# First feed-forward block: the four left-half "all" token sums moved from the vector engine to GpSimd, with new semaphores and a changed count on the shared one

A Trainium2 kernel in raw Bass, reviewed for correctness before it was run.

## The reference

~~~python
import math
import jax, jax.numpy as jnp
from jax import lax
import numpy as np
D_MODEL = 1024
BATCH = 1
SEQ = 512
DEPTH = 2
HEAD_DIM = 64
N_DIFF = 4
DIFF_V = 2 * HEAD_DIM
N_FOX = 8
N_SB = 8
N_BRANCH = 3
D_FF = 2816
Q_BLOCK = 128
EPS = 1e-6
SUBLN_EPS = 1e-5
A_QK = N_DIFF * 2 * HEAD_DIM
W_A = N_DIFF * DIFF_V
W_B = N_FOX * HEAD_DIM
W_C = N_SB * HEAD_DIM
IN_SIZES = (A_QK, A_QK, W_A, W_B, W_B, W_B, N_FOX, W_C, W_C, W_C, N_BRANCH * D_MODEL)
N_IN = 9 * 512 + N_FOX + N_BRANCH * D_MODEL
kernel_name = "hybrid_diff_fox_stickbreak_macaron"
def _rmsnorm(x, g, eps=EPS):
    x32 = x.astype(jnp.float32)
    y = x32 * lax.rsqrt(jnp.mean(x32 * x32, axis=-1, keepdims=True) + eps)
    return (y * g.astype(jnp.float32)).astype(x.dtype)
def _swiglu(x, w1, w3, w2):
    return (jax.nn.silu(x @ w1) * (x @ w3)) @ w2
def _alibi_slopes(n_heads):
    return jnp.asarray([2.0 ** (-8.0 * (h + 1) / n_heads) for h in range(n_heads)], jnp.float32)
def _sweep(block_fn, seq):
    out = lax.map(block_fn, jnp.arange(seq // Q_BLOCK))
    nb, b, h, qb, e = out.shape
    return out.transpose(1, 0, 3, 2, 4).reshape(b, nb * qb, h * e)
def _diff_attention(q, k, v, lq1, lk1, lq2, lk2, subln_g, lam_init):
    b, s = q.shape[:2]
    q = q.reshape(b, s, N_DIFF, 2, HEAD_DIM)
    k = k.reshape(b, s, N_DIFF, 2, HEAD_DIM)
    v = v.reshape(b, s, N_DIFF, DIFF_V)
    f32 = jnp.float32
    lam = (jnp.exp(jnp.sum(lq1.astype(f32) * lk1.astype(f32)))
           - jnp.exp(jnp.sum(lq2.astype(f32) * lk2.astype(f32))) + lam_init)
    slopes = _alibi_slopes(N_DIFF)[:, None, None, None]
    scale = 1.0 / math.sqrt(HEAD_DIM)
    key_pos = jnp.arange(s)
    def block(i):
        qb = lax.dynamic_slice_in_dim(q, i * Q_BLOCK, Q_BLOCK, axis=1)
        dist = (i * Q_BLOCK + jnp.arange(Q_BLOCK))[:, None] - key_pos[None, :]
        logits = (jnp.einsum('bqhcd,bkhcd->bhcqk', qb, k).astype(f32) * scale
                  - slopes * dist.astype(f32))
        logits = jnp.where(dist >= 0, logits, -jnp.inf)
        p = jax.nn.softmax(logits, axis=-1)
        attn = p[:, :, 0] - lam * p[:, :, 1]
        return jnp.einsum('bhqk,bkhe->bhqe', attn.astype(v.dtype), v)
    o = _sweep(block, s).reshape(b, s, N_DIFF, DIFF_V)
    o = _rmsnorm(o, subln_g, SUBLN_EPS) * (1.0 - lam_init)
    return o.reshape(b, s, W_A)
def _forgetting_attention(q, k, v, f_logit, f_bias):
    b, s = q.shape[:2]
    q = q.reshape(b, s, N_FOX, HEAD_DIM)
    k = k.reshape(b, s, N_FOX, HEAD_DIM)
    v = v.reshape(b, s, N_FOX, HEAD_DIM)
    f32 = jnp.float32
    log_f = jax.nn.log_sigmoid(f_logit.astype(f32) + f_bias.astype(f32))
    c = jnp.cumsum(log_f, axis=1).transpose(0, 2, 1)
    scale = 1.0 / math.sqrt(HEAD_DIM)
    key_pos = jnp.arange(s)
    def block(i):
        qb = lax.dynamic_slice_in_dim(q, i * Q_BLOCK, Q_BLOCK, axis=1)
        cq = lax.dynamic_slice_in_dim(c, i * Q_BLOCK, Q_BLOCK, axis=2)
        dist = (i * Q_BLOCK + jnp.arange(Q_BLOCK))[:, None] - key_pos[None, :]
        logits = (jnp.einsum('bqhd,bkhd->bhqk', qb, k).astype(f32) * scale
                  + cq[..., :, None] - c[..., None, :])
        logits = jnp.where(dist >= 0, logits, -jnp.inf)
        p = jax.nn.softmax(logits, axis=-1)
        return jnp.einsum('bhqk,bkhe->bhqe', p.astype(v.dtype), v)
    return _sweep(block, s)
def _stick_breaking_attention(q, k, v):
    b, s = q.shape[:2]
    q = q.reshape(b, s, N_SB, HEAD_DIM)
    k = k.reshape(b, s, N_SB, HEAD_DIM)
    v = v.reshape(b, s, N_SB, HEAD_DIM)
    f32 = jnp.float32
    scale = 1.0 / math.sqrt(HEAD_DIM)
    key_pos = jnp.arange(s)
    def block(i):
        qb = lax.dynamic_slice_in_dim(q, i * Q_BLOCK, Q_BLOCK, axis=1)
        dist = (i * Q_BLOCK + jnp.arange(Q_BLOCK))[:, None] - key_pos[None, :]
        strict = dist > 0
        z = jnp.einsum('bqhd,bkhd->bhqk', qb, k).astype(f32) * scale
        log_keep = jnp.where(strict, jax.nn.log_sigmoid(-z), 0.0)
        later = lax.cumsum(log_keep, axis=3, reverse=True) - log_keep
        w = jnp.where(strict, jnp.exp(jax.nn.log_sigmoid(z) + later), 0.0)
        return jnp.einsum('bhqk,bkhe->bhqe', w.astype(v.dtype), v)
    return _sweep(block, s)
def setup_inputs(seed: int = 0) -> dict:
    key = jax.random.key(seed)
    ks = jax.random.split(key, 24)
    f32 = jnp.float32
    def nrm(k, shape, fan_in):
        return jax.random.normal(k, shape, f32) * fan_in ** -0.5
    def gain(k, shape):
        return 1.0 + 0.05 * jax.random.normal(k, shape, f32)
    return {
        "x": jax.random.normal(ks[0], (BATCH, SEQ, D_MODEL), f32),
        "ffn1_norm": gain(ks[1], (DEPTH, D_MODEL)),
        "ffn1_w1": nrm(ks[2], (DEPTH, D_MODEL, D_FF), D_MODEL),
        "ffn1_w3": nrm(ks[3], (DEPTH, D_MODEL, D_FF), D_MODEL),
        "ffn1_w2": nrm(ks[4], (DEPTH, D_FF, D_MODEL), D_FF),
        "mix_norm": gain(ks[5], (DEPTH, D_MODEL)),
        "w_in": nrm(ks[6], (DEPTH, D_MODEL, N_IN), D_MODEL),
        "forget_bias": jax.random.uniform(ks[7], (DEPTH, N_FOX), f32, 1.0, 4.0),
        "diff_lq1": 0.1 * jax.random.normal(ks[8], (DEPTH, HEAD_DIM), f32),
        "diff_lk1": 0.1 * jax.random.normal(ks[9], (DEPTH, HEAD_DIM), f32),
        "diff_lq2": 0.1 * jax.random.normal(ks[10], (DEPTH, HEAD_DIM), f32),
        "diff_lk2": 0.1 * jax.random.normal(ks[11], (DEPTH, HEAD_DIM), f32),
        "diff_subln": gain(ks[12], (DEPTH, DIFF_V)),
        "proj_a": nrm(ks[13], (DEPTH, W_A, D_MODEL), W_A),
        "proj_b": nrm(ks[14], (DEPTH, W_B, D_MODEL), W_B),
        "proj_c": nrm(ks[15], (DEPTH, W_C, D_MODEL), W_C),
        "w_out": nrm(ks[16], (DEPTH, D_MODEL, D_MODEL), D_MODEL),
        "ffn2_norm": gain(ks[17], (DEPTH, D_MODEL)),
        "ffn2_w1": nrm(ks[18], (DEPTH, D_MODEL, D_FF), D_MODEL),
        "ffn2_w3": nrm(ks[19], (DEPTH, D_MODEL, D_FF), D_MODEL),
        "ffn2_w2": nrm(ks[20], (DEPTH, D_FF, D_MODEL), D_FF),
        "final_norm": gain(ks[21], (D_MODEL,)),
    }
def reference(x, ffn1_norm, ffn1_w1, ffn1_w3, ffn1_w2, mix_norm, w_in, forget_bias,
              diff_lq1, diff_lk1, diff_lq2, diff_lk2, diff_subln, proj_a, proj_b, proj_c,
              w_out, ffn2_norm, ffn2_w1, ffn2_w3, ffn2_w2, final_norm):
    split_idx = np.cumsum(IN_SIZES)[:-1].tolist()
    h = x
    b, s, _ = x.shape
    for l in range(DEPTH):
        h = h + 0.5 * _swiglu(_rmsnorm(h, ffn1_norm[l]), ffn1_w1[l], ffn1_w3[l], ffn1_w2[l])
        u = _rmsnorm(h, mix_norm[l])
        z = u @ w_in[l]
        (a_q, a_k, a_v, b_q, b_k, b_v, b_f, c_q, c_k, c_v, g) = jnp.split(z, split_idx, axis=-1)
        lam_init = 0.8 - 0.6 * math.exp(-0.3 * l)
        o_a = _diff_attention(a_q, a_k, a_v, diff_lq1[l], diff_lk1[l], diff_lq2[l],
                              diff_lk2[l], diff_subln[l], lam_init)
        o_b = _forgetting_attention(b_q, b_k, b_v, b_f, forget_bias[l])
        o_c = _stick_breaking_attention(c_q, c_k, c_v)
        gates = jax.nn.sigmoid(g.reshape(b, s, N_BRANCH, D_MODEL))
        m = (gates[:, :, 0] * (o_a @ proj_a[l])
             + gates[:, :, 1] * (o_b @ proj_b[l])
             + gates[:, :, 2] * (o_c @ proj_c[l]))
        h = h + m @ w_out[l]
        h = h + 0.5 * _swiglu(_rmsnorm(h, ffn2_norm[l]), ffn2_w1[l], ffn2_w3[l], ffn2_w2[l])
    return _rmsnorm(h, final_norm)
_drawn_inputs = setup_inputs
def setup_inputs(seed=0):
    import zlib
    import numpy as np
    out = dict(_drawn_inputs(seed))
    spreads = {}
    factors = {'diff_lq1': 3.531, 'diff_lk2': 3.203}
    for name, (base, spread) in spreads.items():
        noise = np.random.default_rng([zlib.crc32(name.encode()), seed]).standard_normal(out[name].shape)
        drawn = base * np.exp(spread * noise) if base else spread * noise
        out[name] = __import__('jax').numpy.asarray(drawn.astype(out[name].dtype))
    for name, factor in factors.items():
        out[name] = (out[name] * factor).astype(out[name].dtype)
    return out
~~~

## The kernel before

This version passed the check below.

Parts that the change does not touch are left out, as marked.

~~~python
from contextlib import ExitStack, contextmanager
import math
import numpy as np
import concourse.bass as bass
from concourse import mybir
F32 = mybir.dt.float32
F32R = mybir.dt.float32r
BF16 = mybir.dt.bfloat16
F16 = mybir.dt.float16
ACT = mybir.ActivationFunctionType
ALU = mybir.AluOpType
AX_X = mybir.AxisListType.X
P = 128
D_MODEL, SEQ, DEPTH, D_FF = 1024, 512, 2, 2816
HEAD = 64
N_DIFF, N_FOX, N_SB = 4, 8, 8
EPS, SUBLN_EPS = 1e-6, 1e-5
ND = D_MODEL // P
NF = D_FF // P
NQ = SEQ // P
NT = 4
SCALE = 1.0 / math.sqrt(HEAD)
LN_EXP = "natural_log_exp_and_others"
NEG = -1.0e30
FAR = 3.0e38
UNIT = 8
SLOTS = 3
QK_TILES = 18
RAWS = SLOTS + 1
UP_UNITS = 2 * NF
W2_UNITS = 3
DOWN_UNITS = W2_UNITS * ND
PAIR_UNITS = 2 * W2_UNITS
FFN_UNITS = UP_UNITS + DOWN_UNITS
HEAD_UNITS = 9
TAIL_UNITS = 9
MIXER_UNITS = HEAD_UNITS * NT + TAIL_UNITS * ND // 2 + ND
LAYER_UNITS = 2 * FFN_UNITS + MIXER_UNITS
N_UNITS = DEPTH * LAYER_UNITS
PLAIN = 3
HALF = SEQ // 2
PIECES = 7
assert UP_UNITS % RAWS == 0 and 2 * PLAIN % SLOTS == 0 and MIXER_UNITS % SLOTS == 2
Q_OFF = [P * (NQ * (NQ + 1) - (i + 1) * (i + 2)) // 2 for i in range(NQ)]
K_OFF = [P * (j * NQ - j * (j - 1) // 2) for j in range(NQ)]
TRI = P * NQ * (NQ + 1) // 2
PT_OFF, PT_SIZE = K_OFF, TRI
V_COLS = 3 * 2 * SEQ
GAINS = 3 * DEPTH + 1
P_GAIN = 0
P_SUBLN = P_GAIN + GAINS * ND
P_FB = P_SUBLN + DEPTH
P_WF = P_FB + DEPTH
P_LAM = P_WF + DEPTH * ND * N_FOX
P_END = P_LAM + 4 * DEPTH
C_IDENT, C_ONES, C_SEL = 0, P, 2 * P
C_MASK = C_SEL + N_FOX + N_DIFF
C_EPS = C_MASK + 4
C_END = C_EPS + 2
R_CAUSAL, R_BEFORE, R_ONES, ROUNDED = 0, 1, 2, 3
MASK_ZEROS = P + 2
TAIL_ORDER = (1, 2, 0)
LATE = tuple(range(PLAIN, NF, 2))
GROUPS = (LATE[:4], LATE[4:8])
PLAIN_DOWN = (0, 1, *range(2, NF - 2, 2), *LATE[8:-1], NF - 2, NF - 1)
N_PLAIN = len(PLAIN_DOWN)
FIRST_PLACE = 3 * UNIT // 4
LAST_SLOT = 3
LAST_PLACES = (6, 0, 1, 2, 3, 0, 1)
LAST_RIGHT = 2
LEFT_FIRST, LEFT_AHEAD = 4, 5
assert N_PLAIN + 2 * 4 == NF and 2 * N_PLAIN == 3 * UNIT + 4
LANDINGS = tuple(DEPTH * (2 * (UP_UNITS // RAWS + DOWN_UNITS // RAWS) + HEAD_UNITS * NT // SLOTS + TAIL_UNITS // SLOTS
                              + (TAIL_UNITS * (ND // 2 - 1) + RAWS - 1 - k) // RAWS + (ND + SLOTS - 1 - k) // SLOTS)
                 for k in range(SLOTS))
ALIBI_L, ALIBI_R = 4 * N_FOX, 5 * N_FOX
STORES = (0, 2, 4, 6, 8)
ROW_BANKS = (3, 0, 1, 5)
IDLE_PRODUCTS = 14
# ... lines 80 to 87 left out
class Counts:
# ... lines 89 to 95 left out
    def value(self, sem, ahead=0):
        if self.base[sem] is None:
            self.base[sem] = self.eng.snap(self.reg[sem])
        return self.base[sem] + (self.more[sem] + ahead)
# ... lines 100 to 106 left out
    def fold(self):
        for s, n in self.more.items():
            if n:
                self.eng.reg_add(self.reg[s], self.reg[s], n)
            self.more[s] = 0
            self.base[s] = None
    def read(self):
        for s in self.reg:
            self.base[s] = None
    @contextmanager
    def turns(self, first, last):
# ... lines 118 to 123 left out
def trunk(nc, x, stream, params, const, const_r, const_b, out):
    ctx = ExitStack()
    with ctx:
        def sb(name, cols, dt=F32):
            return ctx.enter_context(nc.sbuf_tensor(name, [P, cols], dt))
        def sb_two(name, cols):
            with nc.sbuf_tensor(name + "_whole", [P, cols], F32) as values:
                pass
            return values, sb(name, cols, F32R)
        O_HI, O_LO = 0, 3 * NT * SEQ
        QK = 2 * O_LO
        PT_HI = QK + QK_TILES * SEQ
        PT_LO = PT_HI + PT_SIZE
        AREA = PT_LO + PT_SIZE + 2 * P
        assert AREA >= NF * 2 * SEQ
        M_HI, M_LO, SPARE = QK, QK + ND * SEQ, QK + 2 * ND * SEQ
# ... lines 140 to 157 left out
        before_b, causal_w = masks[:, 0:NQ * P], masks[:, MASK_ZEROS:]
        par = sb("par", P_END)
        lam = sb("lam", 16)
        stat = sb("stat", 24)
# ... lines 162 to 189 left out
        FIRST, SECOND_LATE, BOTH_LATE = range(3)
# ... lines 191 to 194 left out
        ACROSS, TURNED, ALL = range(3)
        SUMS_AT = (NF - 1) * 2 * SEQ
        def token_sum(which, k, tail=False):
# ... lines 198 to 207 left out
            return parts
        def whole(which, k, tail=False):
            m = which * 4 + k
            at = 8 * 2 * SEQ + m * HALF
# ... lines 212 to 214 left out
        DIFF, SCALED, SECOND, OWN, LAST = range(5)
        DOWN = 2
# ... lines 217 to 222 left out
        def hidden_sum(which, k):
# ... lines 224 to 226 left out
            if which == DIFF:
                return v_area[:, at:at + HALF], v_area[:, 4 * HALF + at:4 * HALF + at + HALF]
            if which == OWN:
                return v_area[:, 8 * HALF + at:8 * HALF + at + HALF], u_lo[:, last_two:last_two + HALF]
            return u_hi[:, last_two:last_two + HALF], area[:, NF * 2 * SEQ + at:NF * 2 * SEQ + at + HALF]
        def hidden_sum_whole(which, k):
# ... lines 233 to 235 left out
            if which == DIFF:
                return v_area_whole[:, 4 * HALF + at:4 * HALF + at + HALF]
            if which == OWN:
                return u_lo_whole[:, last_two:last_two + HALF]
            return area_whole[:, NF * 2 * SEQ + at:NF * 2 * SEQ + at + HALF]
# ... lines 241 to 246 left out
        def banks(s):
            return 3 * s, 3 * s + 1, 3 * s + 2
        def h_half(d, right):
            return h[:, d * SEQ + right * HALF:d * SEQ + right * HALF + HALF]
        def piece(w, k):
# ... lines 252 to 261 left out
        def piece_source(n, units, tail=False):
            if n == 2:
                return third_place(tail)
            which, part = ((0, 0), (1, 0), None, (0, 1), (0, 0), (0, 1), (1, 1))[n]
            return raw_piece(units[which], part)
        TURNS = (3, 6, 0, 1, 2, 7, 4, 5)
# ... lines 268 to 287 left out
        acc_hi, acc_lo = (w[:, (PIECES - 1) * SEQ:PIECES * SEQ] for w in (w_hi, w_lo))
        forget_rest, key_sums = (v_area_whole[:, k * SEQ:(k + 1) * SEQ] for k in range(2))
        SQ = tile(5)
        def row_bank(a, b):
            return ROW_BANKS[a + 2 * b]
        def row_result(a, b):
            at = ND * HALF + (2 * a + b) * SEQ
            return scratch[:, at:at + SEQ]
        mean_log, row_rstd = stat[:, 0:2], stat[:, 2:4]
        def token_side(right):
            return slice(right * HALF, (right + 1) * HALF)
        o_sq_hi, o_sq_lo = val(0, 0), val(0, 1)
        ps = ctx.enter_context(nc.psum_tensor("ps", [P, 8, SEQ], F32))
        AUX, OB, SB0 = 2, 3, 4
        def slot(w, k, b=0):
            return w[:, (k * UNIT + b) * P:(k * UNIT + b + 1) * P]
        def sem(name):
            return ctx.enter_context(nc.semaphore(name))
        x_landed = [sem(f"x_landed{k}") for k in range(4)]
        warm_set = sem("warm_set")
        cst_landed = sem("cst_landed")
        par_landed = sem("par_landed")
        small_landed = sem("small_landed")
        const_set = sem("const_set")
        zeros_set = sem("zeros_set")
        landed = [sem(f"landed{k}") for k in range(RAWS)]
        sum_set = sem("sum_set")
        snap_set = sem("snap_set")
        w_hi_set = sem("w_hi_set")
        w_set = sem("w_set")
        unit_done = sem("unit_done")
        vec_done = sem("vec_done")
        act_done = sem("act_done")
        pads_set = sem("pads_set")
        h_set = sem("h_set")
        sq_set = sem("sq_set")
        acc_set = sem("acc_set")
        acc_hi_set = sem("acc_hi_set")
        acc_lo_set = sem("acc_lo_set")
        u_hi_set = sem("u_hi_set")
        u_set = sem("u_set")
        ms_set = sem("ms_set")
        rstd_set = sem("rstd_set")
        gate_in = sem("gate_in")
        gate_out = sem("gate_out")
        hid_set = sem("hid_set")
        g_hi_set = sem("g_hi_set")
        g_set = sem("g_set")
        g_part_set = sem("g_part_set")
        first_half_set = sem("first_half_set")
        lam_in = sem("lam_in")
        lam_mm = sem("lam_mm")
        lam_out = sem("lam_out")
        wf_hi_set = sem("wf_hi_set")
        wf_set = sem("wf_set")
# ... lines 343 to 471 left out
                base = layer * LAYER_UNITS
                up_loads(base, (0, 1, 2))
                down_loads(base + UP_UNITS)
                loads(base, FFN_UNITS, HEAD_UNITS * NT + TAIL_UNITS - SLOTS)
                tail_loads(base + (FFN_UNITS + HEAD_UNITS * NT + TAIL_UNITS))
                end = base + (FFN_UNITS + MIXER_UNITS)
                load_next(end + 2, 2)
                load_next(end, 0)
                load_next(end + 1, 1)
                up_loads(end, (2, 0, 1))
                down_loads(end + UP_UNITS, layer == DEPTH - 1)
            for first, end in zip(STORES, STORES[1:]):
                at = slice(first * HALF, end * HALF)
                sp.wait_ge(y_set, end)
                sp.dma_start(out[:, at], scratch[:, at]).then_inc(stored, 16)
            for a in range(2):
                for b in range(2):
                    sp.wait_ge(y_set if b else y_rows_set, ND + a + 1 if b else a + 1)
                    at = slice(ND * HALF + (2 * a + b) * SEQ, ND * HALF + (2 * a + b + 1) * SEQ)
                    sp.dma_start(out[:, at], row_result(a, b)).then_inc(stored, 16)
            sp.wait_ge(stored, 16 * (len(STORES) - 1 + 4))
            for k in range(SLOTS):
                sp.wait_ge(landed[k], 16 * LANDINGS[k])
        @block.gpsimd
        def _(pool):
            pool.memset(area[:, 0:SEQ].bitcast(F32), 0.0).then_inc(warm_set, 1)
            pool.memset(masks[:, P:MASK_ZEROS + (NQ - 1) * P], 0.0).then_inc(zeros_set, 1)
            for layer in range(DEPTH):
                pool.wait_ge(forget_mm, layer + 1)
                pool.memset(q_rest(2, 0)[half(1), :].bitcast(F32), 0.0).then_inc(pads_set, 1)
                pool.wait_ge(pads_set, 2 * layer + 1)
                pool.memset(q_rest(2, 1)[half(0), :].bitcast(F32), 0.0).then_inc(pads_set, 1)
        @block.tensor
        def _(pe):
            c = Counts(pe, [acc_lo_set, g_part_set, snap_set, w_set, u_set, acc_set, rstd_set, hid_set, g_set, h_set, wf_set, staged,
                            rows_set, qk_set, v_set, max_set, prob_set, pt_set, o_sq, o_rstd, o_norm,
                            o_whole_set, o_set, tail_read, m_set, pads_set])
            def three(dst, hi, lo, x_hi, x_lo, start, stop, **kw):
                pe.matmul(dst, hi, x_hi, start=start, stop=False, **kw)
                pe.matmul(dst, hi, x_lo, start=False, stop=False, **kw)
                return pe.matmul(dst, lo, x_hi, start=False, stop=stop, **kw)
            def u(k):
                return u_hi[:, k * SEQ:(k + 1) * SEQ], u_lo[:, k * SEQ:(k + 1) * SEQ]
            def u_unit(bank, k, part=(0, UNIT), first=False):
                if part[0] == 0:
                    pe.wait_ge(w_set, c.next(w_set))
                for b in range(*part):
                    if first:
                        pe.wait_ge(u_set, c.next(u_set))
                    last = three(ps[:, bank, :], slot(w_hi, k, b), slot(w_lo, k, b), *u(b),
                                 start=b == 0, stop=b == UNIT - 1)
                return last
            def whole_sum_of_squares():
                pe.wait_ge(acc_set, c.next(acc_set, ND))
                pe.matmul(ps[:, 7, :], ones, acc, start=True, stop=True).then_inc(ms_set, 1)
            def sum_of_squares():
# ... lines 528 to 530 left out
                pe.matmul(ps[:, 7, :], ones_r[:], acc_lo, start=False, stop=True).then_inc(ms_set, 1)
            def product(n, dst, x, start, at_place=None):
                pe.wait_ge(w_set, c.next(w_set))
                for k in range(4):
                    at = (n if at_place is None else at_place) * SEQ + k * P
                    last = three(dst, w_hi[:, at:at + P], w_lo[:, at:at + P], *x(k), start=start and k == 0,
                                 stop=k == 3, skip_group_check=True)
# ... lines 538 to 569 left out
            def down_pair(n):
# ... lines 571 to 589 left out
                pieces_set()
                product(2, sums, lambda k: hidden_sum(OWN, k), False, place(2))
                pieces_set()
                product(3, first[:, left], lambda k: hidden_half(1, k, 0), False, place(3))
# ... lines 594 to 597 left out
                pieces_set()
                product(6, second[:, left], lambda k: hidden_sum(LAST, k), False, place(6))
                pe.wait_ge(snap_set, c.next(snap_set))
                plain_down(LAST_SLOT, of, False)
# ... lines 602 to 607 left out
            def last_down_pair():
# ... lines 609 to 627 left out
                pe.wait_ge(snap_set, c.next(snap_set))
                product(2, sums, lambda k: hidden_sum(OWN, k), False, LAST_PLACES[2])
                product(3, first[:, left], lambda k: hidden_half(1, k, 0), False, LAST_PLACES[3])
                pe.wait_ge(snap_set, c.next(snap_set, 2))
                product(4, sums, lambda k: hidden_sum(SECOND, k), False, LAST_PLACES[4])
                c.skip(w_set)
                product(5, first[:, right], lambda k: hidden_half(1, k, 1), False, LAST_PLACES[5])
                product(6, second[:, left], lambda k: hidden_sum(LAST, k), False, LAST_PLACES[6])
                blocks = [(k, b) for k in (2, LAST_SLOT) for b in range(4 if k == LAST_SLOT else UNIT)]
                for k, b in blocks:
# ... lines 638 to 835 left out
            FIRST_BANKS = (0, 5, 6)
# ... lines 837 to 860 left out
            def branch_product(k0, b0, of, n, k):
# ... lines 862 to 869 left out
                if b == UNIT - 1 or k == NT - 1:
                    last.then_inc(unit_done if b == UNIT - 1 else proj_mm, 1)
            def branch_products(k0, b0, of, waits=None):
                for n in range(len(TAIL_ORDER)):
                    if waits:
# ... lines 875 to 929 left out
        def times(gain):
            return par[:, bass.ds(gain, 1)]
        wf_bank = area[:, PT_HI:PT_HI + ND * P]
        def neg_max(buf, i):
# ... lines 934 to 942 left out
        def wf_source(layer, k):
            at = P_WF + layer * (ND * N_FOX) + k * N_FOX
            return par[:, bass.ds(at, N_FOX)].unsqueeze(1).broadcast_to([P, HEAD // N_FOX, N_FOX])
        def wf_part(k, part):
            at = k * P + part * HEAD
# ... lines 948 to 960 left out
        def _(act):
            act.dma_start(par[:], params).then_inc(par_landed, 16)
            act.preload_act_table_set(LN_EXP)
            c = Counts(act, [acc_set, sum_set, *landed, unit_done, act_done, h_set, ms_set, gate_in, hid_set, forget_in,
                             staged, turned, score_set, max_set, probs_turned, o_mm, o_ms,
                             o_whole_set, o_norm, tail_read, m_mid])
            def hi(dst, src):
                return act.activation(dst, src, ACT.Copy)
            def split(k, after=1, raw=None, blocks=UNIT):
                raw = k if raw is None else raw
                if after:
                    act.wait_ge(unit_done, c.next(unit_done, after))
# ... lines 973 to 988 left out
                act.activation(u_lo_whole[:, bass.ds(at, n)], h[:, bass.ds(at, n)], ACT.Copy, scale=times(gain)
                               ).then_inc(gained_set, 1)
            def squares_hi():
                act.wait_ge(acc_set, c.next(acc_set, ND))
                hi(acc_hi, acc).then_inc(acc_hi_set, 1)
            def norm(first=False):
                if not first:
                    act.preload_act_table_set(LN_EXP)
                act.wait_ge(ms_set, c.next(ms_set))
                act.activation(rstd[:], ps[:, 7, :], ACT.Ln, bias=cst[:, C_EPS:C_EPS + 1],
                               scale=1.0 / D_MODEL).then_inc(act_done, 1)
                act.wait_ge(act_done, c.next(act_done))
                act.activation(rstd[:], rstd[:], ACT.Exp, scale=-0.5).then_inc(rstd_set, 1)
            def silu(t):
                act.wait_ge(gate_in, c.next(gate_in))
                act.activation(t, t, ACT.Silu).then_inc(gate_out, 1)
            def hidden_hi(at):
                act.wait_ge(hid_set, c.next(hid_set))
                hi(area[:, bass.ds(at, SEQ)], area_whole[:, bass.ds(at + SEQ, SEQ)]).then_inc(g_hi_set, 1)
            def scaled(k, gain, tail=False):
                act.activation(whole(SCALED, k, tail), h_half(k, 1), ACT.Copy, scale=times(gain)).then_inc(u_hi_set, 1)
            def across_hi(k, tail=False):
                act.wait_ge(sum_set, c.next(sum_set))
                hi(token_sum(ACROSS, k, tail)[0], whole(DIFF, k, tail)).then_inc(u_hi_set, 1)
            def turned_sum_hi(k, tail=False):
                act.wait_ge(sum_set, c.next(sum_set, 1 if k else 5))
                hi(token_sum(TURNED, k, tail)[0], whole(OWN, k, tail)).then_inc(u_hi_set, 1)
            def all_sum_hi(k, tail=False):
                act.wait_ge(sum_set, c.next(sum_set))
                hi(token_sum(ALL, k, tail)[0], whole(LAST, k, tail)).then_inc(u_hi_set, 1)
            def second_hi(k, tail=False):
                hi(token_half(k, 1)[0], whole(SECOND, k, tail)).then_inc(u_hi_set, 1)
            def product_done():
                act.wait_ge(unit_done, c.next(unit_done))
            def piece_hi(n, units, tail=False, at_place=None):
                if n == 0:
                    for k in units:
                        act.wait_ge(landed[k], c.next(landed[k], 16))
                elif n in (1, 2, 5):
                    act.wait_ge(sum_set, c.next(sum_set, 2 if n == 1 else 1))
                hi(piece(w_hi, n if at_place is None else at_place), piece_source(n, units, tail)).then_inc(w_hi_set, 1)
            def snap(s, n, of=None):
                to = (gate_half(s, 0), up_half(s, 0), gate_half(s, 1), up_half(s, 1))[n]
                act.activation(to, half_bank((of or banks(s))[2 if n == 1 else 0]), ACT.Copy).then_inc(snap_set, 1)
            def pair_hi(s, at, first=False, early=False):
                product_done()
                snap(s, 0)
                if first:
                    piece_hi(5, raws(1))
                    piece_hi(6, raws(1))
                piece_hi(0, raws(s))
                if not first:
                    silu(gate_tile(1 - s))
                product_done()
                snap(s, 1)
                product_done()
                snap(s, 2)
# ... lines 1046 to 1070 left out
            def last_pair_hi(s, at):
# ... lines 1072 to 1092 left out
                for k in range(4):
                    hidden_sum_hi(OWN, k)
            def down_hi(n, at, gain, final, to_mixer):
                s, last = n % 2, n == ND // 2 - 1
# ... lines 1097 to 1106 left out
                else:
                    for k in range(4):
                        hidden_sum_hi(LAST, k)
                product_done()
                down_piece(1)
# ... lines 1112 to 1144 left out
            def ffn(gain, final=False, first=False, to_mixer=False):
                own = gain - ND
                scaled(0, own)
                scaled(1, own + 1)
                scaled(2, own + 2)
                scaled(3, own + 3)
                if first:
                    c.skip(acc_set, ND)
                else:
                    squares_hi()
                if first:
                    split(0, raw=3)
                across_hi(0)
                across_hi(1)
                across_hi(2)
                across_hi(3)
                if not first:
                    split(0, raw=3)
                turned_sum_hi(0)
                turned_sum_hi(1)
                turned_sum_hi(2)
                turned_sum_hi(3)
                if first:
                    split(1, raw=0)
                norm(first)
                if first:
                    act.wait_ge(lam_mm, 1)
                    act.activation(lam[:, 4:8], ps[:, 6, 0:2 * DEPTH], ACT.Exp).then_inc(lam_out, 1)
                act.preload_act_table(ACT.Silu)
                all_sum_hi(0)
                silu(plain_tile(0))
                if not first:
                    split(1, raw=0)
                all_sum_hi(1)
                all_sum_hi(2)
                all_sum_hi(3)
                hidden_hi(0)
                split(2, raw=1)
                silu(plain_tile(1))
                product_done()
                piece_hi(0, raws(1))
                piece_hi(1, raws(1))
                hidden_hi(2 * SEQ)
                product_done()
                piece_hi(2, raws(1))
                piece_hi(3, raws(1))
                silu(plain_tile(2))
                product_done()
                piece_hi(4, raws(1))
                second_hi(0)
                second_hi(1)
                second_hi(2)
                second_hi(3)
                pair_hi(0, PLAIN * (2 * SEQ), first=True, early=first)
                with c.turns(0, (NF - PLAIN - 3) // 2) as i:
                    at = i * (4 * SEQ) + (PLAIN + 1) * (2 * SEQ)
                    pair_hi(1, at)
                    pair_hi(0, at + 2 * SEQ)
                pair_hi(1, (NF - 2) * (2 * SEQ))
                last_pair_hi(0, (NF - 1) * (2 * SEQ))
                c.fold()
                for n in range(ND // 2):
                    down_hi(n, 2 * n * SEQ, gain + 2 * n, final, to_mixer)
# ... lines 1208 to 1377 left out
            def mixer(layer, gain):
# ... lines 1379 to 1489 left out
                for k in range(4):
                    all_sum_hi(k, True)
                split(2)
                nxt = tail_raws(1, 0)
# ... lines 1494 to 1515 left out
            act.wait_ge(x_landed[0], 16)
            u_part(0, P_GAIN)
            u_part(SEQ, P_GAIN + 1)
            act.wait_ge(landed[0], c.next(landed[0], 16))
            hi(w_hi[:, 0:SEQ], w_raw[:, 0:SEQ]).then_inc(w_hi_set, 1)
            hi(w_hi[:, SEQ:2 * SEQ], w_raw[:, SEQ:2 * SEQ]).then_inc(w_hi_set, 1)
            for k in range(1, 4):
                act.wait_ge(x_landed[k], 16)
                u_part(2 * k * SEQ, P_GAIN + 2 * k)
                u_part((2 * k + 1) * SEQ, P_GAIN + 2 * k + 1)
            act.wait_ge(landed[1], c.next(landed[1], 16))
            for at in (UNIT * P, UNIT * P + SEQ):
# ... lines 1528 to 1544 left out
            for layer in range(DEPTH):
                ffn(layer * (3 * ND) + (P_GAIN + ND), first=layer == 0, to_mixer=True)
                mixer(layer, layer * (3 * ND) + (P_GAIN + 2 * ND))
                ffn(layer * (3 * ND) + (P_GAIN + 3 * ND), layer == DEPTH - 1)
            end = (ND - 1) * SEQ
            def last_square(right):
# ... lines 1551 to 1553 left out
            def last_gained(right):
                gained(end + right * HALF, HALF, P_GAIN + 3 * DEPTH * ND + ND - 1)
            def root(to, between, mean, n):
                act.wait_ge(last_ms, n)
# ... lines 1558 to 1573 left out
        def _(dve):
# ... lines 1575 to 1579 left out
            def lo(dst, src, hi_part):
                return dve.tensor_tensor(dst, src, hi_part.bitcast(F32), ALU.subtract)
            def split(k, raw=None, blocks=UNIT):
                dve.wait_ge(w_hi_set, c.next(w_hi_set))
                at = slice(k * UNIT * P, (k * UNIT + blocks) * P)
                raw = k if raw is None else raw
                lo(w_lo[:, at], w_raw[:, raw * UNIT * P:(raw * UNIT + blocks) * P], w_hi[:, at]).then_inc(w_set, 1)
                c.skip(w_set)
# ... lines 1588 to 1628 left out
            def across(k, gain, tail=False):
                dve.wait_ge(u_hi_set, c.next(u_hi_set))
                dve.scalar_tensor_tensor(whole(DIFF, k, tail), h_half(k, 0), times(gain), whole(SCALED, k, tail),
                                         ALU.mult, ALU.subtract).then_inc(sum_set, 1)
                c.skip(sum_set)
            def second(k, gain, tail=False):
                dve.scalar_tensor_tensor(whole(SECOND, k, tail), h_half(k + 4, 1), times(gain), whole(SCALED, k, tail),
                                         ALU.mult, ALU.add).then_inc(sum_set, 1)
                c.skip(sum_set)
            def turned_sum(k, gain, tail=False):
                dve.wait_ge(sum_set, c.peek(sum_set, -3))
                dve.scalar_tensor_tensor(whole(OWN, k, tail), h_half(k, 0), times(gain), whole(SECOND, k, tail),
                                         ALU.mult, ALU.subtract).then_inc(sum_set, 1)
                c.skip(sum_set)
            def all_sum(k, gain, tail=False):
                dve.wait_ge(sum_set, c.peek(sum_set, -3))
                dve.scalar_tensor_tensor(whole(LAST, k, tail), h_half(k + 4, 0), times(gain), whole(OWN, k, tail),
                                         ALU.mult, ALU.add).then_inc(sum_set, 1)
                c.skip(sum_set)
            def sum_lo(parts, which, k, tail=False):
                dve.wait_ge(u_hi_set, c.next(u_hi_set))
                lo(parts[1], whole(which, k, tail), parts[0]).then_inc(u_set, 1)
            def piece_lo(n, units, tail=False, at_place=None):
                dve.wait_ge(w_hi_set, c.next(w_hi_set))
                to = n if at_place is None else at_place
                lo(piece(w_lo, to), piece_source(n, units, tail), piece(w_hi, to)).then_inc(w_set, 1)
                c.skip(w_set)
# ... lines 1656 to 1729 left out
            def hidden_own(k):
                dve.wait_ge(sum_set, c.peek(sum_set, -3))
                dve.tensor_tensor(hidden_sum_whole(OWN, k), hidden_whole(0, k, 0), hidden_sum_whole(SECOND, k),
                                  ALU.subtract).then_inc(sum_set, 1)
                c.skip(sum_set)
            def hidden_all(k):
                dve.wait_ge(sum_set, c.peek(sum_set, -3))
                dve.tensor_tensor(hidden_sum_whole(LAST, k), hidden_whole(1, k, 0), hidden_sum_whole(OWN, k), ALU.add
                                  ).then_inc(sum_set, 1)
                c.skip(sum_set)
# ... lines 1740 to 1791 left out
            def down_vec(n, at, gain, final, to_mixer):
# ... lines 1793 to 1811 left out
                if n == 0:
                    dve.wait_ge(g_hi_set, c.next(g_hi_set, 4))
                    for k in range(4):
                        hidden_sum_lo(OWN, k)
                down_piece(3)
                all_four(units, DOWN)
# ... lines 1818 to 1824 left out
                if n == 0:
# ... lines 1826 to 1828 left out
                    for k in range(4):
                        hidden_sum_lo(LAST, k)
                if not (final and last):
                    split(LAST_SLOT, 2 * s + 1, 4)
# ... lines 1833 to 1860 left out
            def lambdas():
                dve.wait_ge(lam_out, 1)
                for layer in range(DEPTH):
# ... lines 1864 to 1866 left out
                    dve.wait_ge(vec_done, c.next(vec_done))
                    dve.tensor_scalar(value, value, -lam_init(layer), None, ALU.add).then_inc(vec_done, 1)
                    dve.wait_ge(vec_done, c.next(vec_done))
                    dve.tensor_scalar(weight, par[:, P_SUBLN + layer:P_SUBLN + layer + 1], 1.0 - lam_init(layer), None,
                                      ALU.mult).then_inc(vec_done, 1)
                    dve.wait_ge(vec_done, c.next(vec_done))
            def last_products(n, at):
                dve.wait_ge(unit_done, c.next(unit_done))
                halved(at, down_banks(n % 2)[1])
            def ffn(gain, final=False, first=False, to_mixer=False):
                own = gain - ND
                across(0, own)
                across(1, own + 1)
                across(2, own + 2)
                across(3, own + 3)
                if first:
                    split(0, raw=3)
                second(0, own + 4)
                second(1, own + 5)
                second(2, own + 6)
                second(3, own + 7)
                if not first:
                    squares_lo()
                turned_sum(0, own)
                turned_sum(1, own + 1)
                turned_sum(2, own + 2)
                turned_sum(3, own + 3)
                if not first:
                    split(0, raw=3)
                sum_lo(token_sum(ACROSS, 0), DIFF, 0)
                sum_lo(token_sum(ACROSS, 1), DIFF, 1)
                sum_lo(token_sum(ACROSS, 2), DIFF, 2)
                sum_lo(token_sum(ACROSS, 3), DIFF, 3)
                all_sum(0, own + 4)
                all_sum(1, own + 5)
                all_sum(2, own + 6)
                all_sum(3, own + 7)
                if first:
                    split(1, raw=0)
                sum_lo(token_sum(TURNED, 0), OWN, 0)
                sum_lo(token_sum(TURNED, 1), OWN, 1)
                sum_lo(token_sum(TURNED, 2), OWN, 2)
                sum_lo(token_sum(TURNED, 3), OWN, 3)
                dve.wait_ge(rstd_set, c.next(rstd_set))
                plain_gate(0)
                sum_lo(token_sum(ALL, 0), LAST, 0)
                plain_up(0)
                if not first:
                    split(1, raw=0)
                sum_lo(token_sum(ALL, 1), LAST, 1)
                sum_lo(token_sum(ALL, 2), LAST, 2)
                sum_lo(token_sum(ALL, 3), LAST, 3)
                hidden_lo(0)
                plain_gate(1)
                split(2, raw=1)
                plain_up(1)
                piece_lo(0, raws(1))
                first_sum(raws(1))
                across_sum(raws(1))
                third_sum(raws(1))
                hidden_lo(2 * SEQ)
                piece_lo(1, raws(1))
                plain_gate(2)
                piece_lo(2, raws(1))
                piece_lo(3, raws(1))
                all_four(raws(1))
                plain_up(2)
# ... lines 1934 to 1952 left out
            def forget(layer):
# ... lines 1954 to 1966 left out
                dve.wait_ge(vec_done, c.next(vec_done))
                dve.tensor_scalar(y, y, par[:, bass.ds(layer + P_FB, 1)], None, ALU.add).then_inc(forget_in, 1)
                dve.wait_ge(forget_in, layer * 4 + 1)
                dve.tensor_scalar(neg, y, -1.0, 0.0, ALU.mult, ALU.max).then_inc(vec_done, 1)
# ... lines 1971 to 2013 left out
            def rows(head, branch, hd):
                o = half(1 - hd)
                dve.tensor_scalar(q_rest(branch, hd)[o, :], bias_l[o, :], cst[o, bass.ds(head + C_SEL, 1)], None,
                                  ALU.mult).then_inc(rows_set, 1)
            def block_max(buf, i):
# ... lines 2019 to 2022 left out
            def share_out(buf, i, done):
# ... lines 2024 to 2026 left out
                q = query_block(buf, i)
                dve.tensor_scalar(q, q, inverse(buf, i), None, ALU.mult).then_inc(done, 1)
                c.skip(done)
            def share_out_all(buf):
# ... lines 2031 to 2033 left out
                for i in range(NQ):
                    q = query_block(buf, i)
                    dve.tensor_scalar(q, q, inverse(buf, i), None, ALU.mult).then_inc(vec_done, 1)
                c.skip(vec_done, NQ)
            def differences(layer):
# ... lines 2039 to 2041 left out
                dve.wait_ge(vec_done, c.next(vec_done))
                dve.tensor_scalar(inverses(1), inverses(1), lam[:, bass.ds(layer, 1)], None, ALU.mult).then_inc(vec_done, 1)
                dve.wait_ge(vec_done, c.next(vec_done))
                for i in range(NQ):
# ... lines 2046 to 2206 left out
            def gate(k, d=1):
                dve.wait_ge(unit_done, c.next(unit_done))
                dve.tensor_tensor(first_gate(k, d), ps[:, k, :], rstd[:], ALU.mult).then_inc(tail_read, 1)
                c.skip(tail_read)
            def plain_mix(n, bank, d, before, done=None):
                m, part = tile(7 if d else 4), tile(5)
                if done:
# ... lines 2214 to 2238 left out
            def gates_vec(p, n, mixed):
# ... lines 2240 to 2245 left out
                else:
# ... lines 2247 to 2252 left out
                    gate_sums(p, 2)
            def pieces_vec(units, p=0, mixed=None):
                piece_lo(0, units, True)
                first_sum(units)
# ... lines 2257 to 2281 left out
            def products_vec(p, mixed):
# ... lines 2283 to 2317 left out
                mixed_lo(d + 1, 6, mixed)
            def pair_mix(bank, gates, done, n=0, mixes=None):
                m, part = tile(6), tile(7)
                dve.wait_ge(done, c.next(done))
# ... lines 2322 to 2410 left out
            dve.tensor_tensor(stat[:, 0:2 * DEPTH], par[:, P_LAM:P_LAM + 2 * DEPTH],
                              par[:, P_LAM + 2 * DEPTH:P_LAM + 4 * DEPTH], ALU.mult).then_inc(lam_in, 1)
            dve.wait_ge(x_landed[0], 16)
            u_part(0, P_GAIN)
# ... lines 2415 to 2528 left out
def small_params(a):
    p = np.zeros((P, P_END), np.float32)
    gains = []
    for n in range(DEPTH):
        gains += [a["ffn1_norm"][n], a["mix_norm"][n], a["ffn2_norm"][n]]
        p[:, P_SUBLN + n] = a["diff_subln"][n]
        p[:, P_FB + n] = np.tile(a["forget_bias"][n], P // N_FOX)
# ... lines 2536 to 2542 left out
def kernel(**inputs):
# ... lines 2544 to 2554 left out
    aps = [nc.dram_tensor(name, v.shape, F32, kind="ExternalInput").ap() for name, v in arrays.items()]
    out = nc.dram_tensor("out", (P, ND * SEQ), F32, kind="ExternalOutput").ap()
# ... lines 2557 to 2563 left out
~~~

## The change

In the first feed-forward block the vector engine is the busy one and GpSimd sits idle, so the four `whole(LAST, k)` sums are handed to GpSimd. It computes each as a scale by the gain followed by an add of `whole(OWN, k)`, and signals `first_all_set`, on which ScalarE waits before it rounds the sum. The vector engine adds 4 to `sum_set` in one step, so every later count on that semaphore stays as it was. The other feed-forward blocks keep the old path.

~~~diff
--- before.py
+++ after.py
@@ -311,8 +311,10 @@
         const_set = sem("const_set")
         zeros_set = sem("zeros_set")
         landed = [sem(f"landed{k}") for k in range(RAWS)]
         sum_set = sem("sum_set")
+        first_all_in = sem("first_all_in")
+        first_all_set = sem("first_all_set")
         snap_set = sem("snap_set")
         w_hi_set = sem("w_hi_set")
         w_set = sem("w_set")
         unit_done = sem("unit_done")
@@ -495,8 +497,14 @@
         @block.gpsimd
         def _(pool):
             pool.memset(area[:, 0:SEQ].bitcast(F32), 0.0).then_inc(warm_set, 1)
             pool.memset(masks[:, P:MASK_ZEROS + (NQ - 1) * P], 0.0).then_inc(zeros_set, 1)
+            for k in range(4):
+                pool.wait_ge(sum_set, 8 + k + 1)
+                pool.tensor_scalar(whole(LAST, k), h_half(k + 4, 0), par[:, P_GAIN + 4 + k:P_GAIN + 5 + k], None, ALU.mult
+                                   ).then_inc(first_all_in, 1)
+                pool.wait_ge(first_all_in, k + 1)
+                pool.tensor_tensor(whole(LAST, k), whole(LAST, k), whole(OWN, k), ALU.add).then_inc(first_all_set, 1)
             for layer in range(DEPTH):
                 pool.wait_ge(forget_mm, layer + 1)
                 pool.memset(q_rest(2, 0)[half(1), :].bitcast(F32), 0.0).then_inc(pads_set, 1)
                 pool.wait_ge(pads_set, 2 * layer + 1)
@@ -1012,10 +1020,12 @@
                 hi(token_sum(ACROSS, k, tail)[0], whole(DIFF, k, tail)).then_inc(u_hi_set, 1)
             def turned_sum_hi(k, tail=False):
                 act.wait_ge(sum_set, c.next(sum_set, 1 if k else 5))
                 hi(token_sum(TURNED, k, tail)[0], whole(OWN, k, tail)).then_inc(u_hi_set, 1)
-            def all_sum_hi(k, tail=False):
+            def all_sum_hi(k, tail=False, first=False):
                 act.wait_ge(sum_set, c.next(sum_set))
+                if first:
+                    act.wait_ge(first_all_set, k + 1)
                 hi(token_sum(ALL, k, tail)[0], whole(LAST, k, tail)).then_inc(u_hi_set, 1)
             def second_hi(k, tail=False):
                 hi(token_half(k, 1)[0], whole(SECOND, k, tail)).then_inc(u_hi_set, 1)
             def product_done():
@@ -1170,15 +1180,15 @@
                 if first:
                     act.wait_ge(lam_mm, 1)
                     act.activation(lam[:, 4:8], ps[:, 6, 0:2 * DEPTH], ACT.Exp).then_inc(lam_out, 1)
                 act.preload_act_table(ACT.Silu)
-                all_sum_hi(0)
+                all_sum_hi(0, first=first)
                 silu(plain_tile(0))
                 if not first:
                     split(1, raw=0)
-                all_sum_hi(1)
-                all_sum_hi(2)
-                all_sum_hi(3)
+                all_sum_hi(1, first=first)
+                all_sum_hi(2, first=first)
+                all_sum_hi(3, first=first)
                 hidden_hi(0)
                 split(2, raw=1)
                 silu(plain_tile(1))
                 product_done()
@@ -1896,14 +1906,17 @@
                 sum_lo(token_sum(ACROSS, 0), DIFF, 0)
                 sum_lo(token_sum(ACROSS, 1), DIFF, 1)
                 sum_lo(token_sum(ACROSS, 2), DIFF, 2)
                 sum_lo(token_sum(ACROSS, 3), DIFF, 3)
-                all_sum(0, own + 4)
-                all_sum(1, own + 5)
-                all_sum(2, own + 6)
-                all_sum(3, own + 7)
                 if first:
+                    dve.sem_inc(sum_set, 4)
+                    c.skip(sum_set, 4)
                     split(1, raw=0)
+                else:
+                    all_sum(0, own + 4)
+                    all_sum(1, own + 5)
+                    all_sum(2, own + 6)
+                    all_sum(3, own + 7)
                 sum_lo(token_sum(TURNED, 0), OWN, 0)
                 sum_lo(token_sum(TURNED, 1), OWN, 1)
                 sum_lo(token_sum(TURNED, 2), OWN, 2)
                 sum_lo(token_sum(TURNED, 3), OWN, 3)
~~~

## The check

The check is the build for the chip, then a run in the instruction-level simulator with its race detector on. The run must end, and the outputs must be finite and agree with the reference within bounds. The ways it can end:

A. it passes
B. a data race: two accesses to the same memory (SBUF, PSUM or DRAM) that nothing orders, a PSUM bank conflict among them
C. a semaphore race: a wait that different increments can meet, or an increment or clear that is not ordered with a wait and can change what the wait sees
D. deadlock or hang: instructions wait on each other for ever, whether the build finds the cycle, the simulator stops, or the run times out
E. NaN or inf turns up in an output or on the way
F. wrong values: finite, but they differ from the reference by more than the check allows
G. a read of memory that was never written or still holds another tile's data, or an access out of bounds
H. the build refuses the kernel: no space, an operand or instruction that the hardware rules do not allow, or a check of the builder such as low-precision accumulation
I. the chip stops the program with an error

## The review, before the run

**Values.** For the first block `own = gain - ND = P_GAIN`, so the old `all_sum(k, own + 4 + k)` used gain column `P_GAIN + 4 + k`. The new code reads `par[:, P_GAIN + 4 + k:P_GAIN + 5 + k]`, which is the same column. `h_half(k + 4, 0)` times gain plus `whole(OWN, k)` is the same arithmetic in fp32, now in two instructions. This is safe.

**GpSimd read after write.** `tensor_tensor` reads what `tensor_scalar` wrote. `pool.wait_ge(first_all_in, k + 1)` stands between them, with one increment per trip, so this is safe.

**Operands.** All are SBUF fp32 with a `[P, 1]` fp32 scalar and no PSUM. `h` and `par` have landed before the vector engine's sums can read them, so a GpSimd wait on `sum_set` inherits that order.

**Consumers of `whole(LAST, k)`.** ScalarE waits on `first_all_set >= k + 1`. The vector engine's `sum_lo(token_sum(ALL, k), LAST, k)` follows through `u_hi_set`. Later writers of `h` and of that part of `area` come after the same chain. The destination columns, 8192 + (16+k)·256 onward, are clear of the warm-up memset at 0..511.

**Deadlock.** In the new loop GpSimd waits only for vector increments 9 to 12, which do not depend on that loop, and for its own `first_all_in`. Its later `forget_mm` waits belong to the mixer. No cycle is visible.

**Counts on `sum_set`.**
- `across` gives 1–4, `second` 5–8 and `turned_sum` 9–12.
- `dve.sem_inc(sum_set, 4)` brings it to 16, and `c.skip(sum_set, 4)` matches.
- ScalarE waits 1–4, then 9–12 (`1 if k else 5`), then 13–16.
- Later blocks therefore see the old totals.

**Order of the increments on `sum_set`.** This place deserves the least trust. The old increments 13–16 rode on `all_sum` instructions. They completed after the `turned_sum` instructions, and `c.peek(sum_set, -3)` also made each wait for one of them. The new increment is a bare semaphore operation. The Trainium skill's PSUM page says semaphore operations run on the sequencer, which waits only for earlier instructions to be dispatched, not completed.

The question is what guarantees that `turned_sum(3)` has finished when `sem_inc` fires:
- `turned_sum(3)` itself waited only for 11 − 3 = 8.
- The four `sum_lo(token_sum(ACROSS, k), DIFF, k)` between them wait on `u_hi_set` 13–16. ScalarE's `across_hi` raises those after `sum_set` 1–4 only.
- No wait for 9, 10, 11 or 12 precedes `sem_inc` on the vector engine.

The proved value when `sem_inc` may fire is therefore 8, and the +4 can make it 12 with no `turned_sum` complete. That meets every wait that stands for those sums:
- `turned_sum_hi(0..3)` on ScalarE, at 9–12.
- GpSimd's `pool.wait_ge(sum_set, 8 + k + 1)`, also at 9–12.

Both readers then take `whole(OWN, k)`. In likely timing the four `sum_lo` instructions give the writes time to finish, so the values would probably be right. The order is still unproved: one wait can be met by two different sets of increments. A `dve.wait_ge(sum_set, 12)` before the `sem_inc`, or an increment carried by a vector instruction, would close it.

The version passes if the detector counts all increments from one engine as ordered, bare ones included. The kernel already needs same-engine waits such as `peek(sum_set, -3)`, which suggests that issue and completion are kept apart.

**Builder.** No shown line of the previous version uses `sem_inc` or GpSimd arithmetic. A refusal is possible but unlikely. Two more semaphores should fit within the 256 on the core, of which some are reserved.

A 0.40, B 0.05, C 0.42, D 0.02, E 0.01, F 0.02, G 0.01, H 0.06, I 0.01

Forecast: C

## The result

The version read memory that it had not written, or went out of bounds.

~~~text
RuntimeError: Attempt to read data for sbuf tensor area_whole (id: 15) accessed memory that's uninitialized
~~~

## The repair

A later version passed the same check. Against the failing version:

~~~diff
--- before.py
+++ after.py
@@ -1902,18 +1902,19 @@
                 turned_sum(2, own + 2)
                 turned_sum(3, own + 3)
                 if not first:
                     split(0, raw=3)
                 sum_lo(token_sum(ACROSS, 0), DIFF, 0)
                 sum_lo(token_sum(ACROSS, 1), DIFF, 1)
                 sum_lo(token_sum(ACROSS, 2), DIFF, 2)
                 sum_lo(token_sum(ACROSS, 3), DIFF, 3)
                 if first:
+                    dve.wait_ge(sum_set, c.value(sum_set))
                     dve.sem_inc(sum_set, 4)
                     c.skip(sum_set, 4)
                     split(1, raw=0)
                 else:
                     all_sum(0, own + 4)
                     all_sum(1, own + 5)
                     all_sum(2, own + 6)
                     all_sum(3, own + 7)
                 sum_lo(token_sum(TURNED, 0), OWN, 0)
~~~

## Why

**The fault.** In the first feed-forward block the change replaces four `all_sum` instructions by a bare semaphore operation:

`dve.sem_inc(sum_set, 4)`

The old increments 13 to 16 were carried by `all_sum`, whose `dve.wait_ge(sum_set, c.peek(sum_set, -3))` held each one until the matching `turned_sum` had signalled. The new increment has no such wait. The Trainium skill's PSUM page says that a semaphore operation is executed by the sequencer, which waits only for earlier engine instructions to be dispatched, not completed.

**The arithmetic.**
- `across`, `second` and `turned_sum` raise `sum_set` to 4, 8 and 12.
- `turned_sum(3)` waits for 11 − 3 = 8. This is the last wait on `sum_set` before the `sem_inc`.
- The four `sum_lo(token_sum(ACROSS, k), DIFF, k)` wait on `u_hi_set`. ScalarE raises it in `across_hi`, which needs only counts 1 to 4.

The `sem_inc` can therefore run while `turned_sum` instructions are in flight. If j of the four have signalled, the semaphore goes from 8 + j to 12 + j. Even at j = 0 that meets every wait that stands for them: `turned_sum_hi(0..3)` on ScalarE at 9 to 12, and `pool.wait_ge(sum_set, 8 + k + 1)` on GpSimd at 9 to 12.

**How the message comes about.** Both readers then take `whole(OWN, k)`. With `OWN` equal to 3, `at = 8 * 2 * SEQ + m * HALF` puts the four pieces at columns 11264 to 12287. The warm-up memset covers only `area[:, 0:SEQ]`, columns 0 to 511. This is the first block, so nothing shown has written those columns before `turned_sum` does. A reader released too soon therefore finds bytes that were never written, and the simulator stops at that read of `area_whole`.

**The repair.** It is one line before the increment:

`dve.wait_ge(sum_set, c.value(sum_set))`

The vector engine's count is 12 there. No other increment of `sum_set` is shown before that point, so the semaphore reaches 12 only when all four `turned_sum` instructions have completed. The +4 then moves it from 12 to 16, and counts 9 to 12 again mean completed sums. This restores the missing order and is a cure, not a way of silencing the check.

**What is not at fault.** The repair leaves all of these unchanged, and the later version passed with them:
- the GpSimd loop, its `first_all_in` and `first_all_set`;
- the extra wait in `all_sum_hi`;
- the total of 4 and the `c.skip(sum_set, 4)`.

**What is not settled.** The message names neither the engine nor the instruction. The early reader may be `turned_sum_hi` on ScalarE or the `tensor_tensor` on GpSimd. The number of `turned_sum` instructions complete at that moment is not shown either. That `whole` lies in `area_whole` for this block is inferred from the message, because part of its body is left out.

## On a chip

It could do harm on a chip too: the skill's PSUM page says a sequencer-run increment can fire before earlier engine instructions complete. ScalarE or GpSimd could then read old SBUF bytes in `whole(OWN, k)`, which would give wrong sums that depend on timing; no skill page names an error that would report it. No run on a chip is shown.

## The review in hindsight

The review named the cause and chose another letter. It found that no wait for 9 to 12 precedes `sem_inc`, derived a proved value of 8, listed both readers that are released too soon, and proposed `dve.wait_ge(sum_set, 12)`, which is the repair.

The step that went wrong is: "In likely timing the four `sum_lo` instructions give the writes time to finish, so the values would probably be right." It assumed that instructions placed between the writes and the increment delay the increment. Nothing guarantees that: apart from its wait, the sequencer only hands each one over, and that wait is on `u_hi_set`, which `across_hi` can already have met. The review quoted both facts a few lines earlier.

The second omission was to ask what the early reader would find. This is the first block, and the review itself noted that the warm-up memset covers columns 0 to 511, while `whole(OWN, k)` begins at 11264. An early read there is a read of bytes never written, which stops the run by itself. That consequence deserved far more than 0.01 for G.

## What to carry to other kernels

When increments carried by engine instructions are replaced by a bare increment on the same semaphore, check that the issuing engine first waits for every earlier count. Without that wait or an explicit drain, the new increment can stand in for work still in flight. Instructions between the work and the increment that do not themselves wait for the work are no substitute for that wait. Then ask whether the released reader's bytes have ever been written: on their first use, an early read can stop the simulator as a read of uninitialized memory.
